# A change to a kernel

A Trainium2 kernel in Tile for eight cores. Each change is traced through the code before it is run; then its result is given, and at the end why.

## The inputs

From the reference program:

~~~python
D_MODEL = 2048
BATCH = 1
SEQ = 256
DEPTH = 2
CHUNK = 64
MIX_A = D_MODEL
MIX_B = D_MODEL
MIX = MIX_A + MIX_B
H_A = 8
DV_A = MIX_A // H_A
DK_A = DV_A // 2
QK_A = H_A * DK_A
H_B = 8
DB = MIX_B // H_B
CONV_W = 4
LRU_C = 8.0
EPS = 1e-6
SEG_SIZES = [2 * QK_A, MIX_A, MIX_A, MIX_A, H_A, H_A, MIX_B, MIX_B]
SPLIT_AT = [int(s) for s in np.cumsum(SEG_SIZES)[:-1]]
N_IN = int(sum(SEG_SIZES))
kernel_name = "hymba_style_mlstm_rglru_trunk"
_drawn_inputs = setup_float32
def setup_float32(seed: int = 0) -> dict:
    key = jax.random.key(0)
    ks = jax.random.split(key, 20)
    f32 = jnp.float32
    n = lambda k, shp: jax.random.normal(k, shp, f32)
    u_lam = jax.random.uniform(ks[13], (DEPTH, MIX_B), f32, 0.9, 0.999)
    s_lam = u_lam ** (1.0 / LRU_C)
    return {
        "x": n(ks[0], (BATCH, SEQ, D_MODEL)),
        "norm_g": 1.0 + 0.02 * n(ks[1], (DEPTH, D_MODEL)),
        "w_in": n(ks[2], (DEPTH, D_MODEL, N_IN)) * (D_MODEL ** -0.5),
        "i_bias": 0.1 * n(ks[3], (DEPTH, H_A)),
        "f_bias": jnp.linspace(3.0, 6.0, H_A, dtype=f32)[None, :] + 0.1 * n(ks[4], (DEPTH, H_A)),
        "qk_conv": n(ks[5], (DEPTH, CONV_W, 2 * QK_A)) * (CONV_W ** -0.5),
        "head_norm_g": 1.0 + 0.02 * n(ks[6], (DEPTH, MIX_A)),
        "lru_conv_w": n(ks[7], (DEPTH, CONV_W, MIX_B)) * (CONV_W ** -0.5),
        "lru_conv_b": 0.02 * n(ks[8], (DEPTH, MIX_B)),
        "w_a": n(ks[9], (DEPTH, H_B, DB, DB)) * (DB ** -0.5),
        "b_a": 0.02 * n(ks[10], (DEPTH, MIX_B)),
        "w_x": n(ks[11], (DEPTH, H_B, DB, DB)) * (DB ** -0.5),
        "b_x": 0.02 * n(ks[12], (DEPTH, MIX_B)),
        "lam": jnp.log(s_lam) - jnp.log1p(-s_lam),
        "w_out": n(ks[14], (DEPTH, MIX, D_MODEL)) * (MIX ** -0.5),
        "final_g": 1.0 + 0.02 * n(ks[15], (D_MODEL,)),
    }
def setup_float32(seed=0):
    import zlib
    import numpy as np
    out = dict(_drawn_inputs(seed))
    spreads = {}
    factors = {'i_bias': 27.637, 'head_norm_g': 4.782, 'b_a': 64.0, 'b_x': 39.946, 'final_g': 7.561}
    for name, (base, spread) in spreads.items():
        noise = np.random.default_rng([zlib.crc32(name.encode()), seed]).standard_normal(out[name].shape)
        drawn = base * np.exp(spread * noise) if base else spread * noise
        out[name] = __import__('jax').numpy.asarray(drawn.astype(out[name].dtype))
    for name, factor in factors.items():
        out[name] = (out[name] * factor).astype(out[name].dtype)
    return out
def setup_inputs():
    return {k: jnp.asarray(v).astype(jnp.bfloat16) for k, v in setup_float32(0).items()}
~~~

## The kernel

This version passes the check below.

~~~python
from concourse import mybir
import concourse.bass as bass
AF = mybir.ActivationFunctionType
ALU = mybir.AluOpType
F32 = mybir.dt.float32
BF = mybir.dt.bfloat16
AX = mybir.AxisListType
ET = mybir.EngineType
MESH = ("core_a", "core_b", "hbm")
EPS = 1e-6
QKSCALE = (128.0 ** -0.5) * 0.25
def input_shard_spec():
    return {
        "w_out": (None, None, MESH),
        "i_bias": (None, MESH),
        "f_bias": (None, MESH),
        "head_norm_g": (None, MESH),
        "lru_conv_w": (None, None, MESH),
        "lru_conv_b": (None, MESH),
        "w_a": (None, MESH, None, None),
        "b_a": (None, MESH),
        "w_x": (None, MESH, None, None),
        "b_x": (None, MESH),
        "lam": (None, MESH),
        "final_g": (MESH,),
    }
def kernel(tc, ins, outs):
    nc = tc.nc
    out = outs[0]
    w_in, w_out = ins["w_in"], ins["w_out"]
    x = ins["x"][0]
    V, A, G, T, S = nc.vector, nc.scalar, nc.gpsimd, nc.tensor, nc.sync
    from contextlib import ExitStack
    with ExitStack() as st:
        cp = st.enter_context(tc.sbuf_pool(name="cp", bufs=1))
        ps = st.enter_context(tc.psum_pool(name="ps", bufs=1))
        def tile(shape, dt, name):
            return cp.tile(shape, dt, name=name)
        def pproj(shape, dt=F32):
            return ps.tile(shape, dt, name="proj", tag="proj", bufs=4)
        def pmix(shape, dt=F32):
            return ps.tile(shape, dt, name="mix", tag="mix", bufs=4)
        st.enter_context(tc.manual_schedule(engines={ET.PE, ET.Activation, ET.SP, ET.DVE, ET.Pool}))
        def t4k():
            return cp.tile([128, 2048], BF, name="t4k", tag="t4k", bufs=3)
        xt = [t4k(), t4k()]
        def x_half(eng, tb, i):
            eng.dma_start(out=xt[tb][:, i * 1024:(i + 1) * 1024], in_=x[tb * 128:(tb + 1) * 128, i * 1024:(i + 1) * 1024])
        x_half(S, 0, 0)
        prow = tile([128, 128], BF, "prow")
        grow = tile([16, 128], BF, "grow")
        A.dma_start(out=grow[:], in_=ins["norm_g"][0].rearrange("(j p) -> j p", p=128))
        x_half(S, 0, 1)
        x_half(A, 1, 0)
        ident = tile([128, 128], F32, "ident")
        G.memset(ident[:], 0.0)
        G.affine_select(out=ident[:], in_=ident[:], compare_op=ALU.not_equal, fill=1.0,
                        base=0, pattern=[[-1, 128]], channel_multiplier=1)
        identb = tile([128, 128], BF, "identb")
        V.tensor_copy(identb[:], ident[:])
        pid = nc.sync.partition_id()
        pid_v = nc.vector.partition_id()
        rx, send = {}, {}
        for tb in range(2):
            for h in "ba":
                rx[h, 0, tb] = rx[h, 1, tb] = tile([128, 8, 2, 128], BF, f"rx{h}{tb}")
                for l in range(2):
                    send[h, l, tb] = tile([128, 2, 128], BF, f"tx{h}{l}{tb}")
            rx["x", 0, tb] = rx["x", 1, tb] = tile([128, 8, 260], BF, f"rxx{tb}")
            for l in range(2):
                send["x", l, tb] = tile([128, 260], BF, f"txx{l}{tb}")
        gmine = tile([128, 2, 2, 16], BF, "gmine")
        gall = tile([128, 8, 2, 2, 16], BF, "gall")
        keys = [k for k in rx if k != ("x", 1, 1)] + [("xl", 1, 1), ("xh", 1, 1), "g"]
        cc = st.enter_context(tc.collective(
            replica_groups=[list(range(8))],
            shared_outs=[rx[h, 0, tb][:] for h in "bax" for tb in range(2)] + [gall[:]], sems=len(keys)))
        sem = dict(zip(keys, cc.sems))
        def xhalves(t):
            return t.rearrange("p r c -> p (r c)").rearrange("p (i r c) -> p i r c", i=2, c=130)
        def gather(h, l, tb):
            lo, hi = {"xl": (0, 130), "xh": (130, 260)}.get(h, (0, 258))
            src, dst = send[h[0], l, tb][:], rx[h[0], l, tb][:]
            if h[0] == "x":
                src = src[:, lo:hi]
                dst = xhalves(dst)[:, lo // 130] if len(h) == 2 else dst[:, :, lo:hi]
            else:
                src = src.rearrange("p a b -> p (a b)")
                dst = dst.rearrange("p r a b -> p r (a b)")
            i32 = mybir.dt.int32
            inc = cc.remote_dma_broadcast_einops(dst.bitcast(i32), src.bitcast(i32), remote_sem=sem[h, l, tb], repeat="R p f -> S p R f")
            cc.wait_inc(sem[h, l, tb], inc, acquire=[dst])
        def gather_g():
            src, dst = gmine[:].rearrange("p l j c -> p (l j c)"), gall[:].rearrange("p r l j c -> p r (l j c)")
            i32 = mybir.dt.int32
            inc = cc.remote_dma_broadcast_einops(dst.bitcast(i32), src.bitcast(i32), remote_sem=sem["g"], repeat="R p f -> S p R f")
            cc.wait_inc(sem["g"], inc, acquire=[dst])
        wdma = []
        hold = []
        def sync_dep(d, on):
            tc.add_manual_dep(d.ins, on.ins.name, mybir.DependencyInfo(
                mybir.DependencyClass.Sync, mybir.DependencyReason.DATA), reason="pace")
        def load(dst, src, small=False):
            d = S.dma_start(out=dst, in_=src)
            if len(wdma) >= 3:
                sync_dep(d, wdma[-3])
            for h in hold:
                sync_dep(d, h)
            hold.clear()
            if not small:
                wdma.append(d)
        C_XB, C_CB, C_BA, C_BX, C_LAM, C_HG, C_QK, C_G1 = 0, 16, 20, 24, 28, 32, 36, 52
        NP = 54
        G.dma_start(out=prow[0:16, :], in_=ins["lru_conv_w"].rearrange("l k (s p) -> (l k s) p", p=128))
        for i, nm in enumerate(["lru_conv_b", "b_a", "b_x", "lam", "head_norm_g"]):
            G.dma_start(out=prow[16 + 4 * i:20 + 4 * i, :], in_=ins[nm].rearrange("l (s p) -> (l s) p", p=128))
        ifb = tile([1, 2, 2], BF, "ifb")
        for i, nm in enumerate(["i_bias", "f_bias"]):
            G.dma_start(out=ifb[:, i, :], in_=ins[nm].rearrange("(o l) c -> o (l c)", o=1))
        xs_tok = tile([128, 2, 256], BF, "xs_tok")
        fg = tile([128, 256], BF, "fg")
        W = {}
        def wload(dst, src, parts=2, which=None):
            n = dst.shape[1] // parts
            for i in which or range(parts):
                load(dst[:, i * n:(i + 1) * n], src[:, i * n:(i + 1) * n])
        def win_src(l, off, n):
            return w_in[l, :, bass.ds(pid * n + off, n)].rearrange("(j p) c -> p j c", p=128)
        def wslot(shape):
            return cp.tile(shape, BF, name="wbig", tag="wbig", bufs=10)
        for l in range(2):
            W["xb", l] = wslot([128, 16, 256])
            W["vg", l] = wslot([128, 16, 258])
            W["qk", l] = wslot([128, 16, 2, 128])
            for nm in ["o", "zb", "za", "ob", "oa"]:
                W[nm, l] = wslot([128, 16, 256])
            W["a", l] = tile([128, 2, 256], BF, f"wa{l}")
            W["x", l] = tile([128, 2, 256], BF, f"wx{l}")
        def load_vg(l, lo, hi, small=False):
            load(W["vg", l][:, lo:hi, 0:256], win_src(l, 2048, 256)[:, lo:hi], small)
        def load_group(nm, l):
            if nm in ("ob", "oa"):
                wo_src = w_out[l].rearrange("(j p) c -> p j c", p=128)
                wload(W[nm, l], wo_src[:, 16:32] if nm == "ob" else wo_src[:, 0:16])
            elif nm == "ax":
                load(W["a", l][:], ins["w_a"][l, 0].rearrange("(k p) c -> p k c", p=128), True)
                load(W["x", l][:], ins["w_x"][l, 0].rearrange("(k p) c -> p k c", p=128), True)
            elif nm == "vg":
                for j in range(0, 16, 4):
                    load_vg(l, j, j + 4, j % 8 == 0)
            elif nm == "q":
                wload(W["qk", l][:, :, 0, :], win_src(l, 0, 128))
            elif nm == "ko":
                for i in range(2):
                    wload(W["qk", l][:, :, 1, :], win_src(l, 1024, 128), which=[i])
                    wload(W["o", l], win_src(l, 4096, 256), which=[i])
            else:
                wload(W[nm, l], win_src(l, {"xb": 8208, "zb": 10256, "za": 6144}[nm], 256))
        def xb0(i):
            load(W["xb", 0][:, 4 * i:4 * i + 4], win_src(0, 8208, 256)[:, 4 * i:4 * i + 4], i < 3)
        xb0(0)
        x_half(S, 1, 1)
        xb0(1)
        for l in range(2):
            S.dma_start(out=gmine[:, l], in_=w_in[l, bass.ds(pid * 256, 256), 8192:8208].rearrange("(j p) c -> p j c", p=128))
        xb0(2)
        xb0(3)
        S.dma_start(out=prow[36:52, :], in_=ins["qk_conv"].rearrange("l k (two c) -> (l k two) c", two=2)[:, bass.ds(pid * 128, 128)])
        S.dma_start(out=prow[52:54, :], in_=ins["norm_g"][1, bass.ds(pid * 256, 256)].rearrange("(j p) -> j p", p=128))
        for nm in ("vg", "ax", "q", "ko", "zb", "za", "ob"):
            load_group(nm, 0)
        def oa0(lo, hi):
            load(W["oa", 0][:, lo:hi], w_out[0].rearrange("(j p) c -> p j c", p=128)[:, lo:hi])
        oa0(0, 8)
        oa0(8, 12)
        gather_g()
        def xb1(lo, hi):
            load(W["xb", 1][:, lo:hi], win_src(1, 8208, 256)[:, lo:hi])
        ones = tile([128, 128], F32, "ones")
        V.memset(ones[:], 1.0)
        onesb = tile([128, 128], BF, "onesb")
        V.memset(onesb[:], 1.0)
        epsc = tile([128, 1], F32, "epsc")
        V.memset(epsc[:], EPS)
        tiny = tile([128, 1], F32, "tiny")
        V.memset(tiny[:], 1e-37)
        lnq = tile([128, 1], F32, "lnq")
        V.memset(lnq[:], -1.3862943611198906)
        onecol = tile([128, 1], BF, "onecol")
        V.memset(onecol[:], 1.0)
        mhalf = tile([128, 2], F32, "mhalf")
        V.memset(mhalf[:], -0.5)
        vext, xpad = [], []
        for l in range(2):
            ve = tile([128, 2, 257], BF, f"vext{l}")
            V.memset(ve[:, :, 256:257], 1.0)
            vext.append(ve)
            d = {}
            for nm in ("qk", "xb"):
                t = tile([128, 2, 260], BF, f"pad{nm}{l}")
                V.memset(t[:, :, 0:4], 0.0)
                d[nm] = t
            xpad.append(d)
        U = tile([128, 128], F32, "U")
        G.memset(U[:], 1.0)
        G.affine_select(out=U[:], in_=U[:], compare_op=ALU.is_ge, fill=0.0,
                        base=0, pattern=[[1, 128]], channel_multiplier=-1)
        mask = tile([128, 128], F32, "mask")
        G.memset(mask[:], 0.0)
        G.affine_select(out=mask[:], in_=mask[:], compare_op=ALU.is_ge, fill=1e30,
                        base=0, pattern=[[1, 128]], channel_multiplier=-1)
        low = tile([128, 128], F32, "low")
        V.memset(low[:], -1e30)
        A.preload_act_table_set("natural_log_exp_and_others")
        pw = pmix([128, 128])
        def warm(n):
            for i in range(n):
                T.matmul(pw[:], identb[:], identb[:], start=True, stop=True)
        warm(18)
        gcol = tile([128, 16], F32, "gcol")
        pg = pmix([128, 16], BF)
        T.transpose(pg[:], grow[:], identb[0:16, 0:16])
        V.tensor_copy(gcol[:], pg[:])
        uT0 = [tile([128, 16, 128], BF, f"uT0{tb}") for tb in range(2)]
        ssq = tile([128, 2, 2], F32, "ssq0")
        ssx = tile([128, 2], F32, "ssx")
        def square_x(tb):
            junk = t4k()
            for i in range(2):
                A.activation(junk[:, i * 1024:(i + 1) * 1024], xt[tb][:, i * 1024:(i + 1) * 1024], AF.Square, accum_out=ssq[:, tb, i:i + 1])
        def sum_x(tb):
            V.tensor_add(ssx[:, tb:tb + 1], ssq[:, tb, 0:1], ssq[:, tb, 1:2])
            return ssx[:, tb:tb + 1]
        def load_x(tb, qs=range(4)):
            for q in qs:
                pt = (pproj, pmix)[tb]([128, 4, 128], BF)
                for jj in range(4):
                    j = q * 4 + jj
                    T.transpose(pt[:, jj, :], xt[tb][:, j * 128:(j + 1) * 128], identb[:])
                if (tb, q) == (1, 0):
                    for jj in range(4):
                        A.activation(uT0[tb][:, jj, :], pt[:, jj, :], AF.Copy, scale=gcol[:, jj:jj + 1])
                    continue
                V.tensor_tensor(uT0[tb][:, q * 4:q * 4 + 4, :], pt[:],
                                gcol[:, q * 4:q * 4 + 4].unsqueeze(2).to_broadcast([128, 4, 128]), op=ALU.mult)
        square_x(0)
        load_x(0)
        P = tile([128, NP], F32, "P")
        sp = tile([128, 4], F32, "sp")
        t4 = tile([128, 4], F32, "t4")
        sp4 = tile([128, 4], F32, "sp4")
        hb = tile([128, 8], F32, "hb")
        hg = tile([128, 4], F32, "hg")
        ifbf = tile([128, 2, 2], F32, "ifbf")
        def col(c):
            return P[:, c:c + 1]
        def params():
            pp = pmix([128, NP], BF)
            T.transpose(pp[:], prow[0:NP, :], identb[0:NP, 0:NP])
            V.tensor_copy(P[:], pp[:])
            pi = pmix([128, 4])
            T.matmul(pi[:], onesb[0:1, :], ifb[:].rearrange("o i l -> o (i l)"), start=True, stop=True)
            V.tensor_copy(ifbf[:], pi[:].rearrange("p (i l) -> p l i", i=2))
        def params_soft():
            lam = P[:, C_LAM:C_LAM + 4]
            V.scalar_tensor_tensor(t4[:], lam, -1.0, lam, op0=ALU.mult, op1=ALU.min)
            V.tensor_scalar(sp[:], lam, -1.0, 0.0, op0=ALU.mult, op1=ALU.max)
            V.tensor_scalar(hb[:], P[:, C_BA:C_BA + 8], 0.5, None, op0=ALU.mult)
            V.tensor_scalar(hg[:], P[:, C_HG:C_HG + 4], 0.5, None, op0=ALU.mult)
        def params_act():
            A.activation(t4[:], t4[:], AF.Exp)
            A.activation(t4[:], t4[:], AF.Ln, bias=1.0)
            A.preload_act_table_set("exp_and_others")
        def params_post():
            V.tensor_add(sp[:], sp[:], t4[:])
            V.tensor_scalar(sp4[:], sp[:], 4.0, None, op0=ALU.mult)
        dcv = [{}, {}]
        def conv_diag(l, nm, ks=range(8)):
            c0 = C_QK if nm == "qk" else C_XB
            if 0 in ks:
                dcv[l][nm] = tile([128, 8, 128], BF, f"dcv{nm}{l}")
            t = dcv[l][nm]
            for i in ks:
                G.tensor_scalar(t[:, i, :], identb[:], col(c0 + 8 * l + i), None, op0=ALU.mult)
        x1h = tile([128, 2, 256], BF, "x1h")
        def tl(shape, dt, name, bufs=2):
            return cp.tile(shape, dt, name=name, tag=name, bufs=bufs)
        class Block:
            def __init__(self, l, tb, uT, prev=None):
                self.l, self.tb, self.uT, self.prev = l, tb, uT, prev
                self.c0, self.c1 = tb * 128, (tb + 1) * 128
                self.wd = 128 * (tb + 1)
            def proj(self, nm, ss=range(2), lo=0, hi=16):
                wt = W[nm, self.l]
                if 0 in ss and lo == 0:
                    self.pp = pproj([128, 2, 128])
                for s in ss:
                    for j in range(lo, hi):
                        w = wt[:, j, s, :] if len(wt.shape) == 4 else wt[:, j, s * 128:(s + 1) * 128]
                        T.matmul(self.pp[:, s, :], w, self.uT(j), start=j == 0, stop=j == 15)
            def projj(self, nm, lo, hi):
                wt = W[nm, self.l]
                if lo == 0:
                    self.pp = pproj([128, 2, 128])
                for j in range(lo, hi):
                    for s in range(2):
                        T.matmul(self.pp[:, s, :], wt[:, j, s * 128:(s + 1) * 128], self.uT(j), start=j == 0 and s == 0, stop=j == 15 and s == 1)
            def tproj(self, wt, n):
                p = pproj([128, n])
                for j in range(16):
                    T.matmul(p[:], self.uT(j), wt[:, j, :], start=j == 0, stop=j == 15)
                return p
            def conv(self, nm):
                pad = xpad[self.l][nm]
                pc = pmix([128, 2, 128])
                for s in range(2):
                    for k in range(4):
                        T.matmul(pc[:, s, :], dcv[self.l][nm][:, 2 * k + s, :],
                                 pad[:, s, self.c0 + 1 + k:self.c0 + 129 + k], start=k == 0, stop=k == 3)
                return pc
            def rms(self, ssum):
                ms = tl([128, 1], F32, "ms")
                V.tensor_scalar(ms[:], ssum, 1.0 / 2048.0, EPS, op0=ALU.mult, op1=ALU.add)
                self.rc = tl([128, 1], F32, "rc")
                G.tensor_tensor(self.rc[:], ms[:], mhalf[:, 0:1], op=ALU.pow)
            def rms_post(self):
                self.hr = tl([128, 1], F32, "hr")
                V.tensor_scalar(self.hr[:], self.rc[:], 0.5, None, op0=ALU.mult)
                self.dg = tl([128, 2, 128], BF, "dg")
                V.tensor_scalar(self.dg[:, 0, :], ident[:], self.rc[:], None, op0=ALU.mult)
                V.scalar_tensor_tensor(self.dg[:, 1, :], ident[:], self.rc[:], self.dg[:, 0, :], op0=ALU.mult, op1=ALU.subtract)
            def rbc(self):
                prb = pmix([128, 128])
                for i in range(2):
                    T.matmul(prb[:], onesb[:], self.dg[:, i, :], start=i == 0, stop=i == 1)
                rb = tl([128, 128], F32, "rb")
                A.activation(rb[:], prb[:], AF.Copy)
                self.rb2 = rb[:].unsqueeze(1).to_broadcast([128, 2, 128])
            def pad(self, nm):
                V.tensor_tensor(xpad[self.l][nm][:, :, 4 + self.c0:4 + self.c1], self.pp[:], self.rb2, op=ALU.mult)
            def convb(self, ks=range(4)):
                l, c0, pad = self.l, self.c0, xpad[self.l]["xb"]
                if 0 in ks:
                    self.xc = tl([128, 2, 128], BF, "xc")
                    self.xa = tl([128, 2, 128], F32, "xa")
                xc, xa = self.xc, self.xa
                for k in ks:
                    for s in range(2):
                        src, w = pad[:, s, c0 + 1 + k:c0 + 129 + k], col(C_XB + 8 * l + 2 * k + s)
                        if k == 0:
                            V.tensor_scalar(xa[:, s, :], src, w, col(C_CB + 2 * l + s), op0=ALU.mult, op1=ALU.add)
                        else:
                            V.scalar_tensor_tensor((xc if k == 3 else xa)[:, s, :], src, w, xa[:, s, :], op0=ALU.mult, op1=ALU.add)
            def gates(self):
                l, xc = self.l, self.xc
                tr = tl([128, 2, 128], F32, "tr")
                ti = tl([128, 2, 128], F32, "ti")
                for wt, t, b0 in ((W["a", l], tr, 0), (W["x", l], ti, 4)):
                    pg = pmix([128, 2, 128])
                    for s in range(2):
                        for k in range(2):
                            T.matmul(pg[:, s, :], wt[:, k, s * 128:(s + 1) * 128], xc[:, k, :], start=k == 0, stop=k == 1)
                    for s in range(2):
                        A.activation(t[:, s, :], pg[:, s, :], AF.Tanh, scale=0.5, bias=hb[:, b0 + 2 * l + s:b0 + 2 * l + s + 1])
                self.tr, self.ti = tr, ti
            def gates_b(self):
                aa = self.aa = tl([128, 2, 128], F32, "aa")
                tq = self.tq = tl([128, 2, 128], F32, "tq")
                tr = self.tr
                for s in range(2):
                    V.tensor_scalar(tr[:, s, :], tr[:, s, :], 1.0, sp4[:, 2 * self.l + s:2 * self.l + s + 1], op0=ALU.add, op1=ALU.mult)
                A.activation(aa[:], tr[:], AF.Exp, scale=-1.0)
                A.activation(tq[:], tr[:], AF.Tanh)
            def gates_post(self):
                ti, aa, tq, xc = self.ti, self.aa, self.tq, self.xc
                a2 = self.a2 = tl([128, 2, 128], F32, "a2")
                G.tensor_mul(ti[:], ti[:], xc[:])
                G.tensor_add(ti[:], ti[:], xc[:])
                V.tensor_mul(a2[:], aa[:], aa[:])
                V.scalar_tensor_tensor(a2[:], a2[:], 1.0, tq[:], op0=ALU.add, op1=ALU.mult)
            def lru_ln(self):
                A.activation(self.a2[:], self.a2[:], AF.Ln, bias=tiny[:])
            def lru_exp(self):
                A.activation(self.a2[:], self.a2[:], AF.Exp, scale=0.5, bias=lnq[:])
                G.tensor_mul(self.ti[:], self.ti[:], self.a2[:])
            def scan(self):
                self.hB = tl([128, 2, 128], F32, "hB")
                for s in range(2):
                    init = 0.0 if self.tb == 0 else self.prev.hB[:, s, 127:128]
                    V.tensor_tensor_scan(self.hB[:, s, :], self.aa[:, s, :], self.ti[:, s, :], init, op0=ALU.mult, op1=ALU.add)
            def gatecols(self):
                l = self.l
                wt = W["vg", l][:].rearrange("p (r j) c -> p r j c", j=2)
                for h in range(2):
                    V.tensor_copy(wt[:, :, :, 256 + h:257 + h], gall[:, :, l, :, bass.ds(pid_v + 8 * h, 1)])
            def vg(self, g2, lo=0, hi=16):
                l = self.l
                if lo == 0:
                    self.pv = pproj([128, 258])
                pv = self.pv
                for j in range(lo, hi):
                    T.matmul(pv[:], self.uT(j), W["vg", l][:, j, :], start=j == 0, stop=j == 15)
            def vg_post(self, g2):
                self.v_out()
                self.g_out(g2)
            def v_out(self):
                A.activation(vext[self.l][:, self.tb, 0:256], self.pv[:, 0:256], AF.Copy, scale=self.rc[:])
            def g_out(self, g2):
                l, pv = self.l, self.pv
                V.scalar_tensor_tensor(g2[:, :, self.tb], pv[:, 256:258], self.rc[:], ifbf[:, l, :], op0=ALU.mult, op1=ALU.add)
            def rmat(self, g2, lf):
                tb = self.tb
                ul = tl([128, 128], F32, "ul")
                self.R = tl([128, 129], F32, "R")
                V.tensor_scalar(ul[:], U[:, 0:128], lf[:, tb:tb + 1], None, op0=ALU.mult)
                V.tensor_scalar(self.R[:, 128:129], lf[:, tb:tb + 1], -1.0, None, op0=ALU.mult)
                V.scalar_tensor_tensor(self.R[:, 0:128], ident[:], g2[:, 0, tb:tb + 1], ul[:], op0=ALU.mult, op1=ALU.subtract)
            def decay(self):
                self.pa = pmix([128, 129])
                T.matmul(self.pa[:], ones[:], self.R[:], start=True, stop=True)
            def decay_post(self):
                tb, prev, pa = self.tb, self.prev, self.pa
                PT = self.PT = tl([128, 256], F32, "PT")
                mbc = self.mbc = tl([128, 129], F32, "mbc")
                j2 = tl([128, 128], F32, "j2")
                V.tensor_tensor_reduce(j2[:], pa[:, 0:128], ident[:], 1.0, 0.0, ALU.mult, ALU.add, mbc[:, 128:129])
                init = 0.0
                if tb == 1:
                    sh = tl([128, 2], F32, "sh")
                    V.tensor_scalar(sh[:], prev.mbc[:, 127:129], prev.ntot[:], None, op0=ALU.subtract)
                    init = sh[:, 0:1]
                else:
                    self.ntot = tl([128, 1], F32, "ntot")
                    V.tensor_copy(self.ntot[:], pa[:, 128:129])
                V.tensor_tensor_scan(mbc[:, 0:128], low[:], pa[:, 0:128], init, op0=ALU.max, op1=ALU.max)
                E = self.E = tl([128, 128], F32, "E")
                V.scalar_tensor_tensor(E[:], mbc[:, 0:128], mbc[:, 128:129], mask[:], op0=ALU.subtract, op1=ALU.max)
                if tb == 1:
                    A.activation(PT[:, 128:256], mbc[:, 0:128], AF.Exp, scale=-1.0, bias=sh[:, 1:2])
                A.activation(PT[:, 0:128], E[:], AF.Exp, scale=-1.0)
            def floor(self, i2):
                em = self.em = tl([128, 1], F32, "em")
                j2 = tl([128, 128], F32, "j2")
                V.tensor_tensor_reduce(j2[:], self.E[:], ident[:], -2.0, 0.0, ALU.mult, ALU.add, em[:])
                V.tensor_scalar(em[:], em[:], i2[:, self.tb:self.tb + 1], 87.0, op0=ALU.add, op1=ALU.min)
                A.activation(em[:], em[:], AF.Exp)
            def convqk(self):
                pc = self.conv("qk")
                self.pc = pc
                th = self.th = tl([128, 2, 128], F32, "thqk")
                A.activation(th[:], pc[:], AF.Tanh, scale=0.5)
            def qk_post(self):
                pc, th = self.pc, self.th
                self.qk = tl([128, 2, 128], BF, "qkT")
                V.scalar_tensor_tensor(self.qk[:], th[:], 1.0, pc[:], op0=ALU.add, op1=ALU.mult)
            def score(self):
                wd = self.wd
                pS = pmix([128, 256])
                T.matmul(pS[:, 0:128], self.qk[:, 1, :], self.qk[:, 0, :], start=True, stop=True)
                if self.tb == 1:
                    T.matmul(pS[:, 128:256], self.prev.qk[:, 1, :], self.qk[:, 0, :], start=True, stop=True)
                self.pS = pS
            def score_post(self):
                wd, pS = self.wd, self.pS
                self.sc = tl([128, 256], BF, "sc")
                V.scalar_tensor_tensor(self.sc[:, 0:wd], pS[:, 0:wd], QKSCALE, self.PT[:, 0:wd], op0=ALU.mult, op1=ALU.mult)
            def ogate(self, lo=0, hi=16):
                if lo == 0:
                    self.po = pproj([128, 256])
                for j in range(lo, hi):
                    T.matmul(self.po[:], self.uT(j), W["o", self.l][:, j, :], start=j == 0, stop=j == 15)
            def ogate_post(self):
                self.to = tl([128, 256], F32, "to")
                A.activation(self.to[:], self.po[:], AF.Tanh, scale=self.hr[:])
            def numer(self):
                l, tb = self.l, self.tb
                pn = pmix([128, 257])
                if tb == 1:
                    T.matmul(pn[:], self.sc[:, 128:256], vext[l][:, 0, :], start=True, stop=False)
                T.matmul(pn[:], self.sc[:, 0:128], vext[l][:, tb, :], start=tb == 0, stop=True)
                self.pn = pn
            def numer_post(self):
                pn = self.pn
                hh = self.hh = tl([128, 256], F32, "hh")
                V.scalar_tensor_tensor(hh[:], self.to[:], 1.0, pn[:, 0:256], op0=ALU.add, op1=ALU.mult)
                d2 = tl([128, 1], F32, "d2")
                V.tensor_scalar(d2[:], pn[:, 256:257], pn[:, 256:257], self.em[:], op0=ALU.mult, op1=ALU.max)
                bs = tl([128, 6], F32, "bs")
                V.bn_stats(bs[:], hh[:])
                mv = self.mv = tl([128, 2], F32, "mv")
                V.bn_aggr(mv[:], bs[:])
                V.scalar_tensor_tensor(d2[:], d2[:], 4.0 * EPS, mv[:, 1:2], op0=ALU.mult, op1=ALU.add)
                rs = self.rs = tl([128, 1], F32, "rs")
                G.tensor_tensor(rs[:], d2[:], mhalf[:, 0:1], op=ALU.pow)
                G.tensor_mul(rs[:], rs[:], self.rc[:])
            def hnorm(self):
                self.hn = tl([128, 256], BF, "hn")
                return V.tensor_scalar(self.hn[:], self.hh[:], self.mv[:, 0:1], self.rs[:], op0=ALU.subtract, op1=ALU.mult)
            def za(self, lo=0, hi=16):
                if lo == 0:
                    self.pz = pproj([128, 256])
                for j in range(lo, hi):
                    T.matmul(self.pz[:], self.uT(j), W["za", self.l][:, j, :], start=j == 0, stop=j == 15)
            def za_act(self):
                self.ta = tl([128, 256], F32, "ta")
                A.activation(self.ta[:], self.pz[:], AF.Tanh, scale=self.hr[:])
            def za_post(self):
                ya = self.ya = tl([128, 256], BF, "ya")
                V.scalar_tensor_tensor(ya[:], self.ta[:], 1.0, self.pz[:], op0=ALU.add, op1=ALU.mult)
            def ya_mul(self):
                V.tensor_mul(self.ya[:], self.ya[:], self.hn[:])
            def ya_send(self):
                l, tb = self.l, self.tb
                pt = pmix([128, 2, 128], BF)
                for s in range(2):
                    T.transpose(pt[:, s, :], self.ya[:, s * 128:(s + 1) * 128], identb[:])
                for s in range(2):
                    d = A.activation(send["a", l, tb][:, s, :], pt[:, s, :], AF.Copy, scale=hg[:, 2 * l + s:2 * l + s + 1])
                gather("a", l, tb)
                return d
            def zgate(self, h):
                zz = self.zz = tl([128, 2, 128], BF, "zz" + h)
                V.tensor_tensor(zz[:], self.pp[:], self.rb2, op=ALU.mult)
            def zgate_act(self, h):
                zz = self.zz
                tz = self.tz = tl([128, 2, 128], BF, "tz" + h)
                A.activation(tz[:], zz[:], AF.Tanh, scale=0.5)
            def branch(self, h):
                val = self.hB
                zz, tz = self.zz, self.tz
                zv = tl([128, 2, 128], BF, "zv" + h)
                V.tensor_mul(zv[:], zz[:], val[:])
                d = V.scalar_tensor_tensor(send[h, self.l, self.tb][:], tz[:], 1.0, zv[:], op0=ALU.add, op1=ALU.mult)
                gather(h, self.l, self.tb)
                return d
        def logf(g2):
            af = tl([128, 2], F32, "af")
            f = g2[:, 1, :]
            V.scalar_tensor_tensor(af[:], f, -1.0, f, op0=ALU.mult, op1=ALU.min)
            return af
        def logs(af, b0, b1):
            A.preload_act_table_set("natural_log_exp_and_others")
            A.activation(af[:], af[:], AF.Exp)
            A.activation(af[:], af[:], AF.Ln, bias=1.0)
            b0.lru_ln()
            b1.lru_ln()
            b0.lru_exp()
            b1.lru_exp()
            A.preload_act_table_set("exp_and_others")
        def logf_post(g2, af, b0, b1):
            lf = tl([128, 2], F32, "lf")
            V.scalar_tensor_tensor(lf[:], g2[:, 1, :], 0.0, af[:], op0=ALU.min, op1=ALU.subtract)
            b0.rmat(g2, lf)
            b0.pad("qk")
            b1.rmat(g2, lf)
            b1.pad("qk")
            i2 = tl([128, 2], F32, "i2")
            V.tensor_scalar(i2[:], g2[:, 0, :], -2.0, None, op0=ALU.mult)
            return i2
        def ksrc(l, tb):
            return [(W["o" + h, l], 2 * R + s, rx[h, l, tb][:, R, s, :]) for h in ("ba", "ab")[tb] for R in range(8) for s in range(2)]
        def out0_res(tb):
            po = [pproj([128, 128]) for s in range(2)]
            for s in range(2):
                T.matmul(po[s][:], xs_tok[:, tb, s * 128:(s + 1) * 128], identb[:], start=True, stop=False)
            return po
        def out0_mm(po, tb, lo, hi, ss=range(2)):
            ks = ksrc(0, tb)
            for s in ss:
                for i in range(lo, hi):
                    w, j, y = ks[i]
                    T.matmul(po[s][:], w[:, j, s * 128:(s + 1) * 128], y, start=False, stop=i == 31)
        def out0_post(po, tb):
            c0, c1 = tb * 128, (tb + 1) * 128
            sq = tile([128, 2, 128], BF, f"sq{tb}")
            sd = send["x", 0, tb]
            for s in range(2):
                V.tensor_scalar(sd[:, s * 128:(s + 1) * 128], po[s][:], col(C_G1 + s), None, op0=ALU.mult)
                A.activation(sq[:, s, :], po[s][:], AF.Square)
            for s in range(2):
                A.activation(x1h[:, s, c0:c1], po[s][:], AF.Copy)
            return sq
        def out0_send(sq, tb):
            sd = send["x", 0, tb]
            pss = pmix([128, 1])
            for s in range(2):
                T.matmul(pss[:], sq[:, s, :], onecol[:], start=s == 0, stop=s == 1)
            d = V.tensor_copy(sd[:, 256:258].bitcast(F32), pss[:])
            gather("x", 0, tb)
            return d
        def sumsq(l, tb):
            t = tile([128, 1], F32, f"ss{l}{tb}")
            rv = rx["x", l, tb][:]
            v = xhalves(rv)[:, :, :, 128:130].rearrange("p i r c -> p (i r) c") if (l, tb) == (1, 1) else rv[:, :, 256:258]
            V.tensor_reduce(t[:], v.bitcast(F32).rearrange("p r b -> p b r"), axis=AX.X, op=ALU.add)
            return t
        def fin_mm(tb, c0, n, pf=None, lo=0, hi=32):
            if pf is None:
                pf = pproj([128, n])
                first = True
                for s in range(c0 // 128, (c0 + n) // 128):
                    o = s * 128 - c0
                    T.matmul(pf[:, o:o + 128], x1h[:, s, tb * 128:(tb + 1) * 128], identb[:], start=first, stop=False)
                    first = False
            for i, (w, j, y) in list(enumerate(ksrc(1, tb)))[lo:hi]:
                T.matmul(pf[:], y, w[:, j, c0:c0 + n], start=False, stop=i == 31)
            return pf
        def fin_post(pf, tb, c0, n, acc, o=0):
            sd = send["x", 1, tb]
            sj = tl([128, n], BF, f"sj{n}")
            A.activation(sj[:], pf[:], AF.Square, accum_out=acc)
            return V.tensor_mul(sd[:, o:o + n], pf[:], fg[:, c0:c0 + n])
        def fin_half(pf, i):
            sd = send["x", 1, 1]
            return fin_post(pf, 1, i * 128, 128, sd[:, 130 * i + 128:130 * i + 130].bitcast(F32), 130 * i)
        def fin_norm(tb):
            t = sumsq(1, tb)
            rf = tile([128, 1], F32, f"rf{tb}")
            A.activation(rf[:], t[:], AF.Ln, scale=1.0 / 2048.0, bias=epsc[:])
            A.activation(rf[:], rf[:], AF.Exp, scale=-0.5)
            return rf
        def fin_out(tb, rf, parts, engs):
            of = t4k()
            n, m = 2048 // parts, 8 // parts
            rv = rx["x", 1, tb][:]
            for i in range(parts):
                o = of[:, i * n:(i + 1) * n].rearrange("p (r c) -> p r c", c=256)
                if tb == 0:
                    V.tensor_scalar(o, rv[:, i * m:(i + 1) * m, 0:256], rf[:], None, op0=ALU.mult)
                else:
                    src = xhalves(rv)[:, :, i * m:(i + 1) * m, 0:128].rearrange("p i r c -> p r i c")
                    V.tensor_scalar(o.rearrange("p r (i c) -> p r i c", i=2), src, rf[:], None, op0=ALU.mult)
                engs[i % len(engs)].dma_start(out=out[0, tb * 128:(tb + 1) * 128, i * n:(i + 1) * n], in_=of[:, i * n:(i + 1) * n])
        def back(b0, b1, g2, after, fill):
            af = logf(g2)
            for blk in (b0, b1):
                blk.proj("qk", [0], 0, 8)
            b0.gates_post()
            b1.gates()
            for blk in (b0, b1):
                blk.proj("qk", [0], 8, 16)
            for blk in (b0, b1):
                blk.proj("qk", [1], 0, 8)
            b0.ogate(0, 8)
            b1.ogate(0, 8)
            for blk in (b0, b1):
                blk.proj("qk", [1], 8, 16)
            b1.gates_b()
            b1.gates_post()
            logs(af, b0, b1)
            i2 = logf_post(g2, af, b0, b1)
            b0.ogate(8, 16)
            b0.convqk()
            b0.ogate_post()
            b0.decay()
            b1.ogate(8, 16)
            b1.convqk()
            b1.ogate_post()
            b1.decay()
            b0.scan()
            b0.decay_post()
            b0.qk_post()
            b0.projj("zb", 0, 8)
            b0.score()
            b1.qk_post()
            b0.score_post()
            b0.floor(i2)
            b1.decay_post()
            b1.score()
            b0.projj("zb", 8, 16)
            b0.zgate("b")
            b0.zgate_act("b")
            b1.score_post()
            b0.numer()
            b0.numer_post()
            after("b", 0, b0.branch("b"))
            b0.za()
            b0.za_act()
            b1.floor(i2)
            b0.za_post()
            b0.hnorm()
            b0.ya_mul()
            b1.numer()
            b1.za()
            b1.za_act()
            b1.projj("zb", 0, 8)
            after("a", 0, b0.ya_send())
            b1.numer_post()
            b1.za_post()
            b1.hnorm()
            b1.ya_mul()
            b1.scan()
            b1.projj("zb", 8, 16)
            b1.zgate("b")
            fill(0)
            after("a", 1, b1.ya_send())
            b1.zgate_act("b")
            fill(1)
            after("b", 1, b1.branch("b"))
        A0 = Block(0, 0, lambda j: uT0[0][:, j, :])
        A1 = Block(0, 1, lambda j: uT0[1][:, j, :], A0)
        g20 = tile([128, 2, 2], F32, "g20")
        load_x(1, [0, 1])
        A0.projj("xb", 0, 4)
        A0.rms(sum_x(0))
        load_x(1, [2, 3])
        square_x(1)
        A1.projj("xb", 0, 4)
        A0.projj("xb", 4, 8)
        A1.projj("xb", 4, 8)
        A1.rms(sum_x(1))
        A0.rms_post()
        A0.projj("xb", 8, 12)
        A1.projj("xb", 8, 12)
        params()
        params_soft()
        conv_diag(0, "qk")
        A0.gatecols()
        A0.projj("xb", 12, 16)
        A1.projj("xb", 12, 16)
        A1.rms_post()
        for tb in range(2):
            V.tensor_copy(xs_tok[:, tb, :], xt[tb][:, bass.ds(pid_v * 256, 256)])
        A0.rbc()
        A0.pad("xb")
        A0.vg(g20, 0, 4)
        A1.rbc()
        params_act()
        A0.convb()
        A1.vg(g20, 0, 4)
        A1.pad("xb")
        A1.convb()
        params_post()
        for i in range(1, 4):
            A0.vg(g20, 4 * i, 4 * i + 4)
            if i < 3:
                A1.vg(g20, 4 * i, 4 * i + 4)
        A0.vg_post(g20)
        A0.gates()
        A1.vg(g20, 12, 16)
        A1.vg_post(g20)
        A0.gates_b()
        def after0(h, tb, d):
            hold.append(d)
            if (h, tb) == ("b", 0):
                oa0(12, 16)
            elif (h, tb) == ("a", 0):
                xb1(0, 4)
            elif (h, tb) == ("b", 1):
                xb1(4, 8)
        po0 = []
        def fill0(part):
            if part == 0:
                po0.extend(out0_res(0))
                out0_mm(po0, 0, 0, 16, [0])
            else:
                out0_mm(po0, 0, 0, 16, [1])
        def u1(tb):
            return lambda j: rx["x", 0, tb][:, j // 2, (j % 2) * 128:(j % 2 + 1) * 128]
        B0 = Block(1, 0, u1(0))
        B1 = Block(1, 1, u1(1), B0)
        back(A0, A1, g20, after0, fill0)
        out0_mm(po0, 0, 16, 32)
        sq0 = out0_post(po0, 0)
        po1 = out0_res(1)
        out0_mm(po1, 1, 0, 4)
        hold.append(out0_send(sq0, 0))
        xb1(8, 12)
        xb1(12, 16)
        load_vg(1, 0, 4)
        B0.gatecols()
        conv_diag(1, "qk")
        out0_mm(po1, 1, 4, 32)
        sq1 = out0_post(po1, 1)
        g21 = tile([128, 2, 2], F32, "g21")
        B0.projj("xb", 0, 4)
        hold.append(out0_send(sq1, 1))
        load_vg(1, 4, 8, True)
        load_vg(1, 8, 16)
        for nm in ("ax", "q", "ko", "zb", "za", "ob", "oa"):
            load_group(nm, 1)
        S.dma_start(out=fg[:], in_=ins["final_g"][:].partition_broadcast(128))
        B0.rms(sumsq(0, 0)[:])
        B0.rms_post()
        B0.projj("xb", 4, 16)
        B0.vg(g21, 0, 4)
        B0.rbc()
        B0.pad("xb")
        B1.rms(sumsq(0, 1)[:])
        B0.convb(range(0, 2))
        B1.rms_post()
        B0.convb(range(2, 4))
        B1.proj("xb")
        B0.vg(g21, 4, 16)
        B0.vg_post(g21)
        B1.rbc()
        B1.pad("xb")
        B1.vg(g21, 0, 8)
        B1.convb()
        B0.gates()
        B1.vg(g21, 8, 16)
        B1.v_out()
        B0.gates_b()
        B1.g_out(g21)
        pf0 = []
        def fill1(part):
            if part == 0:
                pf0.append(fin_mm(0, 0, 256, None, 0, 7))
            else:
                fin_mm(0, 0, 256, pf0[0], 7, 16)
        back(B0, B1, g21, lambda h, tb, d: None, fill1)
        A.preload_act_table_set("natural_log_exp_and_others")
        sd = send["x", 1, 0]
        fin_post(fin_mm(0, 0, 256, pf0[0], 16, 32), 0, 0, 256, sd[:, 256:258].bitcast(F32))
        gather("x", 1, 0)
        pfa = fin_mm(1, 0, 128, None, 0, 16)
        pfb = fin_mm(1, 128, 128, None, 0, 16)
        fin_half(fin_mm(1, 0, 128, pfa, 16, 32), 0)
        gather("xl", 1, 1)
        rf0 = fin_norm(0)
        fin_half(fin_mm(1, 128, 128, pfb, 16, 32), 1)
        gather("xh", 1, 1)
        fin_out(0, rf0, 2, [S])
        fin_out(1, fin_norm(1), 4, [S, A])
~~~

## The check

Each version is built for the chip and then run in the instruction-level simulator with its race detector on. The run must end, and the outputs must be finite and agree with the reference within bounds. A version can fail by a data race, a semaphore race, a deadlock, NaN or inf, wrong values, a read of memory that it has not written, or a refusal by the build. The simulator fills memory that was never written with NaN and refuses most reads of bytes that still belong to an earlier tile. Tile gives a tile its slot at its first write; tiles of one tag take their slots in the order in which the code first writes them, while other ready work may be reordered; a deadlock over slots is found when the kernel is built. The race detector takes semaphore waits and drains, with what follows from them, as order. Queue order serves between TensorE's matmuls and transposes, except in the row-tile case below; on another engine it does not order a compute instruction's write after an earlier compute instruction's read, whatever the distance. It also counts as data races, when nothing orders them, two engines on one PSUM bank and 32-partition quadrant, reads included; two matmuls from different row tiles of one tiling mode into one bank and quadrant; and two Pool instructions in which different Q7 cores both read or both write the same 16 partitions, the cores being counted from each operand's start partition. A wait on an engine's compute instruction covers its earlier compute instructions. Most reads of SBUF or PSUM bytes last written under another tensor's name are refused, padding included.

## Change 1, to the kernel above

~~~diff
--- before.py
+++ after.py
@@ -319,7 +319,7 @@
                                  pad[:, s, self.c0 + 1 + k:self.c0 + 129 + k], start=k == 0, stop=k == 3)
                 return pc
             def rms(self, ssum):
-                ms = tl([128, 1], F32, "ms")
+                ms = self.ms = tl([128, 1], F32, "ms")
                 V.tensor_scalar(ms[:], ssum, 1.0 / 2048.0, EPS, op0=ALU.mult, op1=ALU.add)
                 self.rc = tl([128, 1], F32, "rc")
                 G.tensor_tensor(self.rc[:], ms[:], mhalf[:, 0:1], op=ALU.pow)
@@ -383,9 +383,10 @@
             def lru_exp(self):
                 A.activation(self.a2[:], self.a2[:], AF.Exp, scale=0.5, bias=lnq[:])
                 G.tensor_mul(self.ti[:], self.ti[:], self.a2[:])
-            def scan(self):
-                self.hB = tl([128, 2, 128], F32, "hB")
-                for s in range(2):
+            def scan(self, ss=range(2)):
+                if 0 in ss:
+                    self.hB = tl([128, 2, 128], F32, "hB")
+                for s in ss:
                     init = 0.0 if self.tb == 0 else self.prev.hB[:, s, 127:128]
                     V.tensor_tensor_scan(self.hB[:, s, :], self.aa[:, s, :], self.ti[:, s, :], init, op0=ALU.mult, op1=ALU.add)
             def gatecols(self):
@@ -491,8 +492,7 @@
                 V.bn_aggr(mv[:], bs[:])
                 V.scalar_tensor_tensor(d2[:], d2[:], 4.0 * EPS, mv[:, 1:2], op0=ALU.mult, op1=ALU.add)
                 rs = self.rs = tl([128, 1], F32, "rs")
-                G.tensor_tensor(rs[:], d2[:], mhalf[:, 0:1], op=ALU.pow)
-                G.tensor_mul(rs[:], rs[:], self.rc[:])
+                G.tensor_scalar(rs[:], d2[:], self.ms[:], -0.5, op0=ALU.mult, op1=ALU.pow)
             def hnorm(self):
                 self.hn = tl([128, 256], BF, "hn")
                 return V.tensor_scalar(self.hn[:], self.hh[:], self.mv[:, 0:1], self.rs[:], op0=ALU.subtract, op1=ALU.mult)
@@ -687,9 +687,10 @@
             after("a", 0, b0.ya_send())
             b1.numer_post()
             b1.za_post()
+            b1.scan([0])
             b1.hnorm()
             b1.ya_mul()
-            b1.scan()
+            b1.scan([1])
             b1.projj("zb", 8, 16)
             b1.zgate("b")
             fill(0)
@@ -753,8 +754,9 @@
             if part == 0:
                 po0.extend(out0_res(0))
                 out0_mm(po0, 0, 0, 16, [0])
+                out0_mm(po0, 0, 0, 2, [1])
             else:
-                out0_mm(po0, 0, 0, 16, [1])
+                out0_mm(po0, 0, 2, 16, [1])
         def u1(tb):
             return lambda j: rx["x", 0, tb][:, j // 2, (j % 2) * 128:(j % 2 + 1) * 128]
         B0 = Block(1, 0, u1(0))
@@ -805,9 +807,9 @@
         pf0 = []
         def fill1(part):
             if part == 0:
-                pf0.append(fin_mm(0, 0, 256, None, 0, 7))
+                pf0.append(fin_mm(0, 0, 256, None, 0, 9))
             else:
-                fin_mm(0, 0, 256, pf0[0], 7, 16)
+                fin_mm(0, 0, 256, pf0[0], 9, 16)
         back(B0, B1, g21, lambda h, tb, d: None, fill1)
         A.preload_act_table_set("natural_log_exp_and_others")
         sd = send["x", 1, 0]
~~~

### Trace

1. Hunks in order.
 - `rms`: the `[128,1]` F32 tile of tag "ms" (2 slots) is also kept as `self.ms`.
 - `scan`: gains `ss`; `hB` (tag "hB", 2 slots) is created only when 0 is in `ss`.
 - `numer_post`: two Pool instructions on `rs` become one `G.tensor_scalar` reading `d2` and `self.ms`.
 - `back`: `b1.scan()` becomes `b1.scan([0])` before `b1.hnorm()` and `b1.scan([1])` after `b1.ya_mul()`.
 - `fill0`: matmuls 0 and 1 of `po0[1]` move from part 1 to part 0.
 - `fill1`: the split point of the `pf0` chain moves from 7 to 9.

2. Lifetime of "ms". The first writes in code order are A0.rms, A1.rms, B0.rms, B1.rms, hence slots 0, 1, 0, 1. The new last read of A0's tile is in A0.numer_post, and of A1's in A1.numer_post, both inside `back(A0, A1, ...)`. `B0.rms(sumsq(0, 0)[:])` comes after that call. Does the third write wait on something that itself waits on B0.rms? A0.numer_post's Pool instruction needs `d2` and `ms` of A0 only, so the release is reachable and there is no cycle. B1.rms reuses slot 1 after A1.numer_post in the same way. No third tile is made before a first reader is issued. The B tiles have no successors.

3. Who writes `self.ms` before the read? `V.tensor_scalar(ms[:], ssum, 1.0 / 2048.0, EPS, ...)` writes all 128 rows in `rms`, long before `numer_post`. The old `G.tensor_tensor(self.rc[:], ms[:], ...)` also reads it, without changing it. `rms` is called on each of the four blocks before `back`, so the attribute exists for all of them.

4. Arithmetic of the new line. Previously rs = d2^-0.5 · rc with rc = ms^-0.5. Now rs = (d2 · ms)^-0.5, which is equal for positive arguments. `ms` is at least EPS. `d2` is max(pn², em) · 4e-6 + variance, with `em` an exponential. Can the product overflow? The `floor` cap is 87, so em ≤ about 6e37, and times 4e-6 is about 2.4e32; `ms` is a mean square of a normalised-scale stream, so the product stays well inside fp32. At the low end the product has the scale of `d2` itself. Neither end adds an inf or a zero under the power.

5. Legality. All operands are `[128,1]` F32 in SBUF, so Pool touches no PSUM. The pointer scalar is read per partition, as `conv_diag` does with `col(...)` on `G.tensor_scalar`. Pool already executes `ALU.pow` with `G.tensor_tensor`. Is a pointer first scalar with an immediate second, and pow as op1, allowed on Pool? The Trainium skill does not list op restrictions for this form; `V.tensor_scalar(tr..., 1.0, sp4[...], ...)` mixes the kinds on VectorE. Nothing printed forbids it on Pool, though this point rests partly on absence and stays as residual risk.

6. Order around that instruction. `d2` is written by VectorE and read by Pool: a cross-engine dependency that Tile guards with a semaphore. `rs` now has one writer, and `hnorm` on VectorE reads it through `self.rs[:]`. The removed `G.tensor_mul(rs[:], rs[:], self.rc[:])` took with it only a Pool read of `rc` and a same-engine read-after-write. Could another reader have relied on that read? `rc` is written by A0, A1, B0, B1 in 2 slots; other readers such as `v_out`, `g_out` and `rms_post` remain tracked themselves. Each Q7 core handles its own 16 partitions, since every operand starts at partition 0, so no two cores share partitions.

7. The split scan, block A1. `scan([0])` makes `hB` and writes `hB[:, 0, :]` with init `self.prev.hB[:, 0, 127:128]`; `scan([1])` writes `hB[:, 1, :]` from `prev.hB[:, 1, 127:128]`. Does the second call make a fresh tile? `if 0 in ss` is false for `[1]`, so `self.hB` persists. Does b0's call still cover both? `b0.scan()` takes `range(2)`. `branch` reads all of `hB` at the end of `back`, after both halves.

8. Inputs at the earlier place. `b1.aa` comes from `gates_b`; `b1.ti` is finished in `b1.lru_exp()` within `logs`, which precedes `b0.convqk()`. `b0.scan()` precedes as well. All are issued before `b1.za_post()`.

9. "hB" slots: A0→0, A1→1, B0→0, B1→1. B0's first write waits for A0's readers: A0.branch and both A1 scans, the latter at `scan([1])` in the first `back`. B1's first write, now at `scan([0])`, waits for A1.branch, the last call of the first `back`. Both waited-on readers lie earlier in the code than the writer, so moving the write a few VectorE lines forward forms no loop.

10. VectorE neighbours. The order is numer_post, za_post, scan 0, hnorm, ya_mul, scan 1, zgate. Scan 0 waits for nothing that hnorm produces, and hnorm's Pool result needs only `d2`, already issued. TensorE's `b1.projj("zb", 8, 16)` follows and needs no scan. The queues cannot block one another here.

11. `fill0`, part 0. `out0_res(0)` makes both `po` tiles and writes both with `start=True`, so `po0[1]` already holds its residual. Then `[0]` runs i=0..15, and `[1]` runs i=0, 1. `ksrc(0, 0)` has "b" first, so i=0 and 1 are R=0, s=0 and 1 of `rx["b",0,0]` with `W["ob",0]` columns j=0, 1. Those received bytes have just been read by the `[0]` chain, after `gather("b", 0, 0)` in b0.branch. Part 1 runs 2..15, and `out0_mm(po0, 0, 16, 32)` ends both. Every index of s=1 occurs once: 2+14+16=32, with stop at 31.

12. Does something break the `po0[1]` chain in between? `b1.ya_send()` transposes go to a `pmix` tile. The skill's PSUM page says that `first_mm` clears bits over the whole bank, so sharing a bank would matter, but live tiles in a PSUM pool take whole banks, and `po0[1]` keeps its own. The number and order of `pproj` allocations do not change, so the 4-slot rotation is as it was.

13. `fill1`. Part 0 creates `pf` and runs i=0..8; i=8 is R=4, s=0 of `rx["b",1,0]`, gathered in B0.branch before fill. Part 1 runs 9..15; later 16..31 follows. Indices total 9+7+16=32, without a gap. The residual matmuls run only when `pf is None`, once.

14. Remote overwrites: layer 1 sends into `rx["b",0,0]` again. The layer 0 reads of that buffer still all precede `out0_post(po0, 0)`, hence `out0_send`, on whose gather the next layer rests. The moved matmuls only go earlier, so that order stands.

15. Weighing. No missed index, stale slot, new bank sharing or waiting loop was found, and the folded power is algebraically the same. The riskiest new access is Pool's late read of `self.ms`, closed by B0.rms standing after the whole of `back(A0, A1, g20, after0, fill0)`. The small remaining doubt is a build refusal of the Pool pow form. The forecast is that the version passes.

Verdict before the run: it passes the check (chance of passing: 92 in 100).

### Result

The version was refused by the build.

~~~text
AssertionError: tensor_scalar on nc.gpsimd: op0=mult and op1=pow must each be one of bypass, add, subtract, mult, max, min, is_equal, is_gt, is_ge, is_le, is_lt, the Pool engine's TENSOR_SCALAR op set (neuron-cc: NCC_IXCG966 "Instruction engine check failed (Pool)"; a bit-vector op pair is a Vector-engine-only form there, NCC_IBIR766). not_equal and the bit-vector ops run on nc.vector.tensor_scalar; divide, pow, mod and abs_max on neither engine's tensor_scalar
~~~

## Trying a fix

The build refuses `G.tensor_scalar(rs[:], d2[:], self.ms[:], -0.5, op0=ALU.mult, op1=ALU.pow)` in `numer_post`. Pool's tensor_scalar takes `mult` but not `pow`, and the message says that VectorE's tensor_scalar takes no `pow` either. Step 5 raised this form only as a doubt. The change introduced it when it folded rs = d2^-0.5 · ms^-0.5 into (d2 · ms)^-0.5. The replaced line used `G.tensor_tensor` with `mhalf`, a form that `rms` still uses. A repair can form d2 · ms by a permitted multiply and take the power through that form. Multiplying on VectorE, where `d2` was just written, keeps one Pool instruction on `rs` and the use of `self.ms`. The other Pool tensor_scalar, in `conv_diag`, uses only `mult`.

~~~diff
--- before.py
+++ after.py
@@ -493,5 +493,6 @@
                 V.scalar_tensor_tensor(d2[:], d2[:], 4.0 * EPS, mv[:, 1:2], op0=ALU.mult, op1=ALU.add)
                 rs = self.rs = tl([128, 1], F32, "rs")
-                G.tensor_scalar(rs[:], d2[:], self.ms[:], -0.5, op0=ALU.mult, op1=ALU.pow)
+                V.tensor_scalar(d2[:], d2[:], self.ms[:], None, op0=ALU.mult)
+                G.tensor_tensor(rs[:], d2[:], mhalf[:, 0:1], op=ALU.pow)
             def hnorm(self):
                 self.hn = tl([128, 256], BF, "hn")
~~~

Both forms already pass elsewhere: `rms_post` multiplies by a pointer scalar on VectorE, and `rms` takes the power on Pool. The product is positive and keeps the folded value. No tile is added. The last read of `ms` moves to VectorE but still precedes `B0.rms`, and Tile orders the in-place write of `d2` and Pool's read. The split scan and moved matmuls have not yet run, so a fault hidden there is the remaining, small risk. Chance of passing: 92 in 100.

The patched version passed the check.

The run confirms that the refusal is gone and that the folded power, the split scan and the moved matmuls pass together; none was tested alone, and the patched version was not run on a chip. The patch cures the fault for the check. It keeps the fold and one Pool instruction on `rs`, and gives up only having the multiply inside that instruction: VectorE carries one more.

## Why change 1 failed

The deciding rule is the builder's, and the message prints it: each op of a Pool `tensor_scalar` is tested against that instruction's own set. The assertion concerns the form of the instruction, so no order of events, slot or value matters. Before the change, these lines were protected because the power went through Pool's `tensor_tensor`, which is another instruction, with the exponent read from `mhalf`.

On a chip. The build refuses this version, so no program exists and nothing reaches a chip.

The trace in hindsight. Step 5 went wrong. It met the right line and asked the right question, then wrote "Nothing printed forbids it on Pool, though this point rests partly on absence", and step 15 still forecast a pass. It took `ALU.pow` in `G.tensor_tensor` as support for `ALU.pow` in `G.tensor_scalar`, though these are different instructions. Its other support, `V.tensor_scalar(tr..., 1.0, sp4[...], ...)`, is on VectorE and speaks only of mixing an immediate with a pointer.

The kernel's code held a hint: both power computations go through a constant tile `mhalf` filled with -0.5, although `tensor_scalar` takes immediates elsewhere. That is no proof; the op set itself is a rule of the builder, which the message prints.

Step 10's "needs only `d2`" leaves out `self.ms`, which the changed Pool instruction also reads; it is written long before, so nothing turns on it. Step 14 is short but holds for the peers' sends too. A peer's layer 1 reads of its `rx["x", 0, 0]` wait for the full announced count, which includes this core's send, and that send follows this core's layer 0 reads of `rx["b", 0, 0]`.

The failing version was never simulated. The patched version was, and its pass agrees with steps 7 to 9 on the split scan and with steps 11 to 14 on the moved matmuls.

To carry over. When a change adds or alters a `tensor_scalar` on Pool, check each of its ops against the Pool `tensor_scalar` op set; `pow` accepted in Pool's `tensor_tensor` does not carry over.
